# A change to a kernel

A Trainium2 kernel in Tile. Each change is traced through the code before it is run; then its result is given, and at the end why.

## The inputs

From the reference program:

~~~python
D_MODEL = 1024
BATCH = 1
SEQ = 1024
DEPTH = 1
DEC_BATCH = 8
DEC_SEQ = 16
PAST_LEN = 1024
CHUNK = 64
Q_BLOCK = 128
HG_HEADS = 4
HG_DK = 128
HG_DV = 128
MLA_HEADS = 4
MLA_NOPE = 128
MLA_ROPE = 64
MLA_V = 128
Q_LORA = 384
KV_LORA = 256
ROPE_THETA = 10000.0
MLA_SCALE = (MLA_NOPE + MLA_ROPE) ** -0.5
MIX_WIDTH = HG_HEADS * HG_DV + MLA_HEADS * MLA_V
IN_WIDTH = 2 * HG_HEADS * HG_DK + 2 * HG_HEADS * HG_DV + Q_LORA + KV_LORA + MLA_ROPE
D_FF = 2816
CONV_W = 3
EPS = 1e-6
kernel_name = 'hymba_hgrn2_mla_convglu_adaln_stream_step'
_drawn_inputs = setup_inputs
def setup_inputs(seed: int = 0) -> dict:
    key = jax.random.key(seed)
    ks = jax.random.split(key, 26)
    D = D_MODEL
    L = DEPTH
    def nrm(k, shape, scale):
        return jax.random.normal(k, shape, jnp.float32) * scale
    return {
        'x_prompt': nrm(ks[0], (BATCH, SEQ, D), 1.0),
        'x_sample': nrm(ks[1], (DEC_BATCH, DEC_SEQ, D), 1.0),
        'c_prompt': nrm(ks[2], (BATCH, D), 1.0),
        'c_sample': nrm(ks[3], (DEC_BATCH, D), 1.0),
        'cache_kv_latent': nrm(ks[4], (L, DEC_BATCH, PAST_LEN, KV_LORA), 1.0),
        'cache_k_rope': nrm(ks[5], (L, DEC_BATCH, PAST_LEN, MLA_ROPE), 1.0),
        'state_hgrn': nrm(ks[6], (L, DEC_BATCH, HG_HEADS, HG_DK, HG_DV), 0.5),
        'state_ffn_conv': nrm(ks[7], (L, DEC_BATCH, CONV_W - 1, D_FF), 1.0),
        'w_ada': nrm(ks[8], (L, D, 6 * D), 0.5 * D ** -0.5),
        'b_ada': nrm(ks[9], (L, 6 * D), 0.01),
        'norm_mix_gain': 1.0 + nrm(ks[10], (L, D), 0.02),
        'w_in': nrm(ks[11], (L, D, IN_WIDTH), D ** -0.5),
        'hg_lb_logits': nrm(ks[12], (L + 1, HG_HEADS * HG_DK), 0.1),
        'hg_norm_gain': 1.0 + nrm(ks[13], (L, HG_DV), 0.02),
        'mla_q_norm_gain': 1.0 + nrm(ks[14], (L, Q_LORA), 0.02),
        'mla_kv_norm_gain': 1.0 + nrm(ks[15], (L, KV_LORA), 0.02),
        'w_uq': nrm(ks[16], (L, Q_LORA, MLA_HEADS * (MLA_NOPE + MLA_ROPE)), Q_LORA ** -0.5),
        'w_uk': nrm(ks[17], (L, KV_LORA, MLA_HEADS, MLA_NOPE), KV_LORA ** -0.5),
        'w_uv': nrm(ks[18], (L, KV_LORA, MLA_HEADS, MLA_V), KV_LORA ** -0.5),
        'w_out': nrm(ks[19], (L, MIX_WIDTH, D), MIX_WIDTH ** -0.5),
        'norm_ffn_gain': 1.0 + nrm(ks[20], (L, D), 0.02),
        'w_up': nrm(ks[21], (L, D, 2 * D_FF), D ** -0.5),
        'conv_w': nrm(ks[22], (L, CONV_W, D_FF), CONV_W ** -0.5),
        'conv_b': nrm(ks[23], (L, D_FF), 0.01),
        'w_down': nrm(ks[24], (L, D_FF, D), D_FF ** -0.5),
        'final_norm_gain': 1.0 + nrm(ks[25], (D,), 0.02),
    }
def setup_inputs(seed=0):
    import zlib
    import numpy as np
    out = dict(_drawn_inputs(seed))
    spreads = {}
    factors = {'cache_kv_latent': 5.074,
     'cache_k_rope': 8.0,
     'norm_mix_gain': 2.996,
     'hg_norm_gain': 8.0,
     'mla_q_norm_gain': 8.0,
     'mla_kv_norm_gain': 3.011,
     'w_uq': 2.827,
     'w_uk': 3.138,
     'norm_ffn_gain': 8.876,
     'conv_b': 37.322,
     'final_norm_gain': 7.757}
    for name, (base, spread) in spreads.items():
        noise = np.random.default_rng([zlib.crc32(name.encode()), seed]).standard_normal(out[name].shape)
        drawn = base * np.exp(spread * noise) if base else spread * noise
        out[name] = __import__('jax').numpy.asarray(drawn.astype(out[name].dtype))
    for name, factor in factors.items():
        out[name] = (out[name] * factor).astype(out[name].dtype)
    return out
~~~

## The kernel

This version passes the check below. Parts that the changes do not touch are left out, as marked.

~~~python
import math
from contextlib import ExitStack
from itertools import chain
import numpy as np
import concourse.bacc as bacc
import concourse.bass as bass
import concourse.tile as tile
from concourse import mybir
from concourse.bass_utils import run_bass_kernel_spmd
F32 = mybir.dt.float32
F32R = mybir.dt.float32r
U8 = mybir.dt.uint8
# ... lines 13 to 15 left out
P = 128
DM = 1024
SEQ = 1024
NB = 8
DS = 16
NSMP = NB * DS
T = SEQ + NSMP
PAST = 1024
HH = 4
QL = 384
KVL = 256
ROPE = 64
DFF = 2816
NFF = DFF // P
EPS = 1e-6
SCALE = (128 + 64) ** -0.5
HSCALE = 128 ** -0.5
KT = DM // P
# ... lines 34 to 39 stand in the diff
SH1, SC1, G1, SH2, SC2, G2 = range(6)
ADA_BLOCKS = (
    [((SC1, i), (SH1, i)) for i in range(8)]
    + [((G1, 2 * i), (G1, 2 * i + 1)) for i in range(4)]
    + [((SC2, i), (SH2, i)) for i in range(8)]
    + [((G2, 2 * i), (G2, 2 * i + 1)) for i in range(4)]
)
V_BADA = 0
V_GMIX = 48
V_GFFN = 56
V_GFIN = 64
V_QG = 72
V_KVG = 75
V_HGG = 77
V_LB = 78
# ... lines 55 to 60 stand in the diff
    s = np.arange(P) % 32
    t = np.arange(32)
    for i, h in enumerate(LEVELS):
        if h == 0:
            ok = s[:, None] == t[None, :]
        else:
            ok = (
                (s[:, None] // (2 * h) == t[None, :] // (2 * h))
                & ((s[:, None] // h) % 2 == 0)
                & ((t[None, :] // h) % 2 == 1)
            )
        m[:, i] = ok
    return m
def _rope_tables():
    half = ROPE // 2
    inv = (10000.0 ** (-np.arange(half) / half)).astype(np.float32)
    pos = np.concatenate([np.arange(SEQ), np.tile(PAST + np.arange(DS), NB)]).astype(np.float32)
    ang = (pos[None, :] * inv[:, None]).astype(np.float32)
    cos = np.cos(ang.astype(np.float64)).astype(np.float32)
    sin = np.sin(ang.astype(np.float64)).astype(np.float32)
    return np.tile(cos, (4, 1)), np.concatenate([-sin, sin, -sin, sin], 0)
def layout(i):
# ... lines 83 to 85 left out
    x = np.concatenate([g["x_prompt"].reshape(SEQ, DM), g["x_sample"].reshape(NSMP, DM)], 0)
    r = {"x": c(x.T.reshape(KT, P, T))}
    cc = np.zeros((32, DM), f)
    cc[0] = g["c_prompt"][0]
    cc[1:9] = g["c_sample"]
    r["c"] = c(cc.T.reshape(KT, P, 32).transpose(1, 0, 2))
    wa = g["w_ada"][0].reshape(KT, P, 6, KT, P)
    r["w_ada"] = c(np.stack([
        np.concatenate([wa[:, :, m, j].transpose(1, 0, 2) for m, j in b], -1) for b in ADA_BLOCKS
    ]))
    w = g["w_in"][0]
    def unit(a):
        return a.reshape(a.shape[0] // P, P, a.shape[1]).transpose(1, 0, 2)
    def cols(a, o, n=P):
        return unit(a[:, o:o + n])
    kp = w[:, 2688:2752]
    r["w_in"] = c(np.stack(
        [cols(w, o + P * h) for h in range(HH) for o in (512, 1536, 0)]
        + [cols(w, 2048 + P * j) for j in range(5)]
        + [unit(np.concatenate([kp, kp], 1))]
    ))
    r["w_hi"] = c(np.stack([cols(w, 1024 + 256 * p, 256) for p in range(2)]))
# ... lines 108 to 116 left out
    r["lat"] = c(lat.reshape(NB, 8, P, KVL).transpose(0, 2, 1, 3))
    r["latT"] = c(lat.reshape(NB, PAST, 2, P).transpose(0, 3, 2, 1))
    r["kpeT"] = c(g["cache_k_rope"][0].transpose(0, 2, 1).reshape(NB // 2, P, PAST))
    r["st_h"] = c(g["state_hgrn"][0].transpose(1, 2, 0, 3))
    r["st_c"] = c(g["state_ffn_conv"][0].reshape(NB, 2, NFF, P).transpose(3, 2, 0, 1))
    wo = g["w_out"][0]
    r["w_out"] = c(np.stack([cols(wo, P * d) for d in range(KT)]))
    wu = g["w_up"][0]
    r["w_up"] = c(np.stack([np.stack([cols(wu, P * j), cols(wu, DFF + P * j)]) for j in range(NFF)]))
    r["w_down"] = c(g["w_down"][0].reshape(NFF, P, DM))
    def ch(a):
        return a.reshape(-1, P).T
# ... lines 129 to 137 left out
    blk = np.arange(P)[:, None] // DS
    bm = np.concatenate([blk % 4 == np.arange(4), blk % 2 == np.arange(2)], 1).astype(f)
    r["cst"] = c(np.concatenate([np.eye(P, dtype=f), np.ones((P, P), f), sel, bm], 1))
# ... lines 141 to 144 left out
OUTS = {
    "y": (KT, P, T),
    "lat_o": (2, P, T),
    "kpe_o": (ROPE, T),
    "sp_o": (HH, P, P),
    "ss_o": (HH, P, NB, P),
    "cv_o": (P, NFF, 9, 2),
}
def unlayout(o):
    y = o["y"].reshape(DM, T).T
    lat = o["lat_o"].reshape(KVL, T).T
    kpe = o["kpe_o"].T
    cv = o["cv_o"].transpose(2, 3, 1, 0).reshape(9, 2, DFF)
    c = np.ascontiguousarray
    return (
        c(y[:SEQ]).reshape(1, SEQ, DM),
        c(y[SEQ:]).reshape(NB, DS, DM),
        c(lat[:SEQ]).reshape(1, 1, SEQ, KVL),
        c(kpe[:SEQ]).reshape(1, 1, SEQ, ROPE),
        c(o["sp_o"]).reshape(1, 1, HH, P, P),
        c(cv[:1]).reshape(1, 1, 2, DFF),
        c(lat[SEQ:]).reshape(1, NB, DS, KVL),
        c(kpe[SEQ:]).reshape(1, NB, DS, ROPE),
        c(o["ss_o"].transpose(2, 0, 1, 3)).reshape(1, NB, HH, P, P),
        c(cv[1:]).reshape(1, NB, 2, DFF),
    )
class Layer:
    def __init__(self, tc, I, O, ctx):
# ... lines 173 to 183 stand in the diff
        return f"{s}{self.n}"
    def u(self, shape=(P, T), dt=F32, s="u"):
        return self.up.tile(list(shape), dt, tag="u", bufs=24, name=self.name(s))
    def b(self, shape=(P, T), dt=F32, s="b"):
        return self.up.tile(list(shape), dt, tag="b", bufs=12, name=self.name(s))
    def s(self, shape, dt=F32):
        return self.up.tile(list(shape), dt, tag="s", bufs=6, name=self.name("s"))
    def t(self, n=1, k="t"):
# ... lines 192 to 197 stand in the diff
        for _ in range(n):
            self.advance(self.bg)
        for _ in range(2):
            self.advance(self.slow)
    def advance(self, gens):
        for g in list(gens):
            if next(g, self) is self:
                gens.remove(g)
    def drain(self, gens=None):
        while gens or (gens is None and self.bg):
            self.advance(gens or self.bg)
    def wload(self, src, shape, eng=None, new=None):
        nc = self.nc
        w = new or self.w
        raw, hi, lo = w(shape), w(shape, F32R), w(shape, F32R)
        nc.sync.dma_start(raw, src)
        if eng == "both":
            with self.tc.high_priority():
                nc.scalar.copy(hi, raw)
                nc.vector.tensor_sub(lo[:, :7], raw[:, :7], hi[:, :7].bitcast(F32))
                nc.gpsimd.tensor_sub(lo[:, 7:], raw[:, 7:], hi[:, 7:].bitcast(F32))
            return hi, lo
# ... lines 220 to 227 stand in the diff
    def mm3(self, out, w, x, start, stop):
        mm = self.nc.tensor.matmul
        mm(out, lhsT=w[0], rhs=x[0], start=start, stop=False)
        mm(out, lhsT=w[0], rhs=x[1], start=False, stop=False)
        mm(out, lhsT=w[1], rhs=x[0], start=False, stop=stop)
    def rstd(self, r, v, l):
        nc = self.nc
        nc.scalar.activation(l, v, AF.Ln)
        nc.scalar.activation(r, l, AF.Exp, scale=-0.5)
        nc.vector.tensor_mul(l, r, r)
        nc.vector.scalar_tensor_tensor(l, v, -0.5, l, op0=ALU.mult, op1=ALU.mult)
        nc.vector.scalar_tensor_tensor(r, l, 1.5, r, op0=ALU.add, op1=ALU.mult)
    def ms(self, v, sq, n, tag="bg"):
        nc = self.nc
        w = sq.shape[-1]
        for o in range(0, w, 512):
            m = min(512, w - o)
            p = self.ps(tag)
            nc.tensor.matmul(p[:, :m], lhsT=self.ones, rhs=sq[:, o:o + m], start=True, stop=True)
            nc.vector.tensor_scalar(v[:, o:o + m], p[:, :m], 1.0 / n, EPS, op0=ALU.mult, op1=ALU.add)
    def explog(self):
        self.tc.keep_in_program_order(self.nc.scalar.preload_act_table_set("natural_log_exp_and_others"))
    def constants(self):
        nc, I = self.nc, self.I
        self.vec = self.const([P, NV])
        cst = self.const([P, 2 * P + 24])
        self.ident, self.ones = cst[:, :P], cst[:, P:2 * P]
        self.sel, self.of4, self.of2 = cst[:, 2 * P:2 * P + 18], cst[:, 2 * P + 18:2 * P + 22], cst[:, 2 * P + 22:]
        self.msk = self.const([P, len(LEVELS), 32], U8)
        self.mod = self.const([P, 6, KT, 9])
        self.sc = [self.const([P, KT, 32]) for _ in range(2)]
        self.explog()
# ... lines 260 to 262 left out
        nc.vector.tensor_copy(self.ones_r, one.to_broadcast([P, P]))
        self.ct = self.s([P, KT, 32])
        nc.sync.dma_start(self.ct, I["c"])
        self.xs = [self.b(s="x") for _ in range(KT)]
        for kt in range(KT):
            nc.sync.dma_start(self.xs[kt][:, :TG], I["x"][kt, :, :TG])
            if kt == 2:
                nc.sync.dma_start(cst, I["cst"])
        nc.sync.dma_start(self.vec, I["vecs"])
    def prepare(self):
        nc, I = self.nc, self.I
# ... lines 274 to 276 left out
        nc.scalar.activation(sg, self.ct[:, :, :9], AF.Exp, scale=-1.0)
# ... lines 278 to 281 left out
        V = self.vec
        nc.vector.tensor_scalar_add(V[:, V_BADA + 8 * SC1:V_BADA + 8 * SC1 + 8], V[:, V_BADA + 8 * SC1:V_BADA + 8 * SC1 + 8], 1.0)
        nc.vector.tensor_scalar_add(V[:, V_BADA + 8 * SC2:V_BADA + 8 * SC2 + 8], V[:, V_BADA + 8 * SC2:V_BADA + 8 * SC2 + 8], 1.0)
        nc.vector.tensor_scalar_mul(V[:, V_QG:V_QG + 3], V[:, V_QG:V_QG + 3], SCALE)
        a, b = V[:, V_LB:V_LB + 4], V[:, V_LB + 4:V_LB + 8]
# ... lines 287 to 301 left out
    def ada_load(self, b, new=None):
# ... lines 303 to 313 left out
    def ada_out(self, part, bs):
# ... lines 315 to 319 left out
        res = self.ps("bg")
        for j in range(2):
            nc.tensor.matmul(res[:, 9 * n * j:9 * n * (j + 1)], lhsT=sb[:, P * j:P * j + P], rhs=self.sel[:, :9 * n], start=True, stop=True)
        for q, b in enumerate(bs):
            for j, (m, i) in enumerate(ADA_BLOCKS[b]):
                bias = self.vec[:, V_BADA + 8 * m + i:V_BADA + 8 * m + i + 1]
# ... lines 326 to 334 left out
        part = self.ps("bg")
# ... lines 336 to 343 left out
                part = part or self.ps("bg")
                self.ada_mm(part, self.sc[i], w, i == 0, i == 1)
            yield from self.ada_out(part, (b, b + 1))
    def smod(self, m, i):
        return self.mod[:, m, i, 1:9].unsqueeze(2).to_broadcast([P, NB, DS])
    def modulate(self, t, kt, sc, sh, lo, hi):
        nc = self.nc
        n = min(hi, SEQ) - lo
        if n > 0:
            nc.scalar.activation(t[:, :n], t[:, :n], AF.Identity, bias=self.mod[:, sh, kt, 0:1], scale=self.mod[:, sc, kt, 0:1])
        if hi > SEQ:
            v = t[:, n:].rearrange("p (b t) -> p b t", t=DS)
            nc.vector.tensor_mul(v, v, self.smod(sc, kt))
            nc.vector.tensor_add(v, v, self.smod(sh, kt))
    def front(self):
        nc, I = self.nc, self.I
        cs = [slice(TG * g, TG * g + TG) for g in range(NTG)]
        xs = self.xs
        h = self.h = [(self.u(dt=F32R, s="hh"), self.u(dt=F32R, s="hl")) for _ in range(KT)]
        r = {}
        def load(g):
            for kt in range(KT):
                nc.sync.dma_start(xs[kt][:, cs[g]], I["x"][kt, :, cs[g]])
        def weight(src, shape, new):
            raw, hi, lo = [f(shape, t) for f, t in zip(new, (F32, F32R, F32R))]
# ... lines 369 to 375 left out
        def stats(g):
            c = cs[g]
            p = self.ps("bg")
            l = self.s([P, TG])
            for kt in range(KT):
                if g == 0:
                    sq = l if kt == KT - 1 else self.s([P, TG])
# ... lines 383 to 397 left out
        def prep(kt, g):
# ... lines 399 to 410 left out
        W, wa = [], []
# ... lines 412 to 439 left out
            banks += [self.ps("mm") for _ in range(4)] + [self.ps("bg") for _ in range(2)]
# ... lines 441 to 475 left out
        outs = [self.u(s="po") for _ in range(3)]
        vs = [self.u([P, NT, P], s="v") for _ in range(2)]
# ... lines 478 to 490 left out
            b = [self.ps("mm") for _ in range(3)]
# ... lines 492 to 504 left out
                p = self.ps("mm")
# ... lines 506 to 509 left out
    def fill(self):
        while self.queue and len(self.ahead) < 2:
            self.ahead.append(self.wload(*self.queue.pop(0)))
    def next_weight(self):
        self.fill()
        w = self.ahead.pop(0)
        self.fill()
        return w
    def unit(self, j, scale=None, steps=4, new=None):
# ... lines 519 to 533 left out
    def vpair(self, pr, steps=3):
        nc = self.nc
        ws = [self.next_weight() for _ in range(2)]
        vs = [self.u([P, NT, P], s="v") for _ in range(2)]
# ... lines 538 to 549 left out
    def hgrn(self, hd, hf, hg, hq, v):
        nc, I = self.nc, self.I
        s0 = self.b([P, NB, P], s="s0")
        nc.sync.dma_start(s0, I["st_h"][hd])
        f, gate = self.b(s="f"), self.b(s="gate")
# ... lines 555 to 569 left out
        for li, h in enumerate(LEVELS + (32,)):
# ... lines 571 to 573 left out
            else:
                X = self.b(s="X")
# ... lines 576 to 593 left out
            pb = self.ps("bg")
# ... lines 595 to 608 left out
            pv = pb[:, :32 * nt].rearrange("p (j t) -> p j t", t=32)
# ... lines 610 to 616 left out
        X = self.b([P, 8, 2, 64], s="X")
# ... lines 618 to 630 left out
        pb = self.ps("bg")
# ... lines 632 to 642 left out
            pb = self.ps("bg")
# ... lines 644 to 649 left out
            pb = self.ps("bg")
# ... lines 651 to 664 left out
        pu = [self.ps("bg") for _ in range(2)]
# ... lines 666 to 672 left out
        pb = self.ps("bg")
# ... lines 674 to 680 left out
        ot, sq = self.b(s="ot"), self.b(s="sq")
# ... lines 682 to 684 left out
            pb = self.ps("bg")
# ... lines 686 to 701 left out
            p = self.ps("bg")[:, :TG]
# ... lines 703 to 710 left out
    def phase_b(self):
        self.mix = [self.dp.tile([P, T], F32, name=self.name("mix")) for _ in range(8)]
        vs = [None] * HH
        units = [(self.I["w_in"][j], [P, KT, P]) for j in range(18)]
        pair = [(self.I["w_hi"][1, :, 4 * i:4 * i + 4], [P, 4, 256]) for i in range(2)]
        self.queue = units[3:9] + pair + units[9:18]
        self.ahead = []
        for hd in range(HH):
            if hd == 0:
                (hf, hg, hq), vs[:2] = self.front()
            else:
                hf, hg, hq = self.unit(3 * hd), self.unit(3 * hd + 1), self.unit(3 * hd + 2, HSCALE)
            if hd == 2:
                vs[2:] = self.vpair(1)
            self.drain()
# ... lines 726 to 728 left out
    def normed(self, tiles, g, n):
        nc, V = self.nc, self.vec
        acc, sq = self.b(s="acc"), self.b(s="sq")
# ... lines 732 to 801 left out
    def mla_in(self):
        nc, I, V = self.nc, self.I, self.vec
        cq = [self.unit(12 + j, steps=3) for j in range(3)]
        lat = []
        self.drain()
# ... lines 807 to 809 left out
        self.cos, self.sin = self.b(s="cos"), self.b(s="sin")
# ... lines 811 to 813 left out
        lat.append(self.unit(15, steps=2, new=self.b))
        lat.append(self.unit(16, steps=2, new=self.b))
        self.drain()
        self.bg.append(self.latent_kv(lat))
        kp = self.unit(17, steps=2)
        self.drain()
# ... lines 820 to 823 left out
        order = (4, 0, 1, 2, 3, 5)
        wq = {}
        for n, u in enumerate(order):
            if n % 2 == 0:
                pr = order[n:n + 2]
                raw, hi, lo = self.w([P, 2, 3, P]), self.w([P, 2, 3, P], F32R), self.w([P, 2, 3, P], F32R)
# ... lines 830 to 835 left out
            if n == 3:
                self.wuk, self.wuv = [], []
                for a, m in ((self.wuk, "w_uk"), (self.wuv, "w_uv")):
                    raw, hi, lo = self.w([P, 2, 512]), self.u([P, 2, 512], F32R), self.u([P, 2, 512], F32R)
# ... lines 840 to 847 left out
            else:
                new = self.u if u == 4 else self.b
                raw = new(s="qr")
# ... lines 851 to 867 left out
    def keys(self, pr):
        nc = self.nc
        K = []
# ... lines 871 to 882 left out
        V = []
# ... lines 884 to 898 left out
        for p, _ in pieces:
# ... lines 900 to 916 left out
    def scores(self, h, pj, K):
        nc, mm = self.nc, self.nc.tensor.matmul
# ... lines 919 to 921 left out
        for i in (2 * pj, 2 * pj + 1):
# ... lines 923 to 927 left out
            pieces = []
# ... lines 929 to 942 left out
    def weights_t(self, pj, Ps):
# ... lines 944 to 946 left out
        for k in range(0, nk, 2):
            pb = self.ps("bg")
            last = k == nk - 2
# ... lines 950 to 962 left out
        po = self.ps("bg")
# ... lines 964 to 975 left out
    def sample_mla(self):
        nc, I, mm = self.nc, self.I, self.nc.tensor.matmul
# ... lines 978 to 981 left out
            p = self.ps("bg")
# ... lines 983 to 987 left out
        p = self.ps("bg")
# ... lines 989 to 991 left out
        for pr in range(NB // 2):
            bs = (2 * pr, 2 * pr + 1)
# ... lines 994 to 1021 left out
            new = self.s([P, DS])
            pb = self.ps("bg")
# ... lines 1024 to 1027 left out
                ps.append(self.ps("bg"))
# ... lines 1029 to 1037 left out
            for o in range(2):
                nc.scalar.activation(pt[:, 512 * o:512 * o + 512], ps[o], AF.Exp, bias=mx[0], accum_out=ls[o])
            for j, b in enumerate(bs):
                r = slice(64 * j, 64 * j + 64)
                nc.scalar.activation(pt[r, PAST + DS * b:PAST + DS * b + DS], new[r], AF.Exp, bias=mx[0][r], accum_out=ls[2][r])
# ... lines 1043 to 1050 left out
            for o in range(0, NT, 4):
                m = min(4, NT - o)
                pb = self.ps("bg")
                for j in range(m):
                    with self.tc.high_priority():
                        nc.tensor.transpose(pb[:, P * j:P * j + P], pt[:, P * (o + j):P * (o + j) + P], self.ident)
                nc.scalar.copy(PT[:, o:o + m], pb[:, :P * m].rearrange("p (j t) -> p j t", t=P))
            yield
            po = self.ps("bg")
            for k in range(NT):
                for j in range(2):
                    rhs = ln if k == 8 else ln_[j][k // 4][:, k % 4]
                    mm(po[64 * j:64 * j + 64, :KVL], lhsT=PT[:, k, 64 * j:64 * j + 64], rhs=rhs, start=k == 0, stop=k == NT - 1, tile_position=(0, 64 * j))
# ... lines 1064 to 1066 left out
            pb = self.ps("bg")
            for c in range(2):
                nc.tensor.transpose(pb[:, P * c:P * c + P], ol[:, P * c:P * c + P], self.ident)
            for j, b in enumerate(bs):
                for c in range(2):
                    nc.scalar.copy(ql[:, c, b], pb[:, P * c + 64 * j:P * c + 64 * j + 64].rearrange("p (h t) -> p h t", t=DS))
            yield
        wv = self.u([P, 2, 512], s="wv")
        nc.sync.dma_start(wv, I["w_uv"])
        pb = self.ps("bg")
        for h in range(HH):
            for c in range(2):
                mm(pb[:, P * h:P * h + P], lhsT=wv[:, c, P * h:P * h + P], rhs=ql[:, c, :, h], start=c == 0, stop=c == 1)
        os_ = self.u([P, HH, P], s="os")
        nc.scalar.copy(os_, pb.rearrange("p (h t) -> p h t", t=P))
        for h in range(HH):
            nc.scalar.dma_start(self.mix[4 + h][:, SEQ:], os_[:, h])
        yield
    def phase_c(self):
        nc = self.nc
        self.mla_in()
        soft, turned = None, None
        for pr in range(2):
            K, V = self.keys(pr)
            if pr == 1:
                self.bg.append(self.sample_mla())
            for i in range(2):
                h = 2 * pr + i
                for pj in range(4):
                    Ps = self.scores(h, pj, K[i])
                    if turned:
                        self.values(*turned)
                    turned = soft and (soft[0], soft[1], self.weights_t(soft[1], soft[2]), soft[3])
# ... lines 1100 to 1133 stand in the diff
        if first:
            nc.scalar.activation(acc, x, AF.Square)
        else:
# ... lines 1137 to 1300 stand in the diff
        for i, a in enumerate(parts):
            nc.tensor.matmul(p, lhsT=self.ones, rhs=a, start=i == 0, stop=i == len(parts) - 1)
        nc.vector.tensor_scalar(v, p, 1.0 / DM, EPS, op0=ALU.mult, op1=ALU.add)
        yield
# ... lines 1305 to 1315 stand in the diff
def body(tc, I, O):
    with ExitStack() as ctx:
        L = Layer(tc, I, O, ctx)
        L.constants()
        L.phase_b()
        L.phase_c()
        L.phase_d()
        L.ffn()
def kernel(**inputs):
    arrays = layout(inputs)
    nc = bacc.Bacc("TRN2", target_bir_lowering=False, num_devices=1)
    I = {k: nc.dram_tensor(f"in_{k}", a.shape, mybir.dt.from_np(a.dtype), kind="ExternalInput").ap() for k, a in arrays.items()}
    O = {k: nc.dram_tensor(f"out_{k}", list(s), F32, kind="ExternalOutput").ap() for k, s in OUTS.items()}
    with tile.TileContext(nc) as tc:
        body(tc, I, O)
    r = run_bass_kernel_spmd(nc, [{f"in_{k}": a for k, a in arrays.items()}], core_ids=[0])
    return unlayout({k: r.results[0][f"out_{k}"] for k in OUTS})
~~~

## The check

Each version is built for the chip and then run in the instruction-level simulator with its race detector on. The run must end, and the outputs must be finite and agree with the reference within bounds. A version can fail by a data race, a semaphore race, a deadlock, NaN or inf, wrong values, a read of memory that it has not written, or a refusal by the build. The simulator fills memory that was never written with NaN and refuses most reads of bytes that still belong to an earlier tile. Tile gives a tile its slot at its first write; tiles of one tag take their slots in the order in which the code first writes them, while other ready work may be reordered; a deadlock over slots is found when the kernel is built. The race detector takes semaphore waits and drains, with what follows from them, as order. Queue order serves between TensorE's matmuls and transposes, except in the row-tile case below; on another engine it does not order a compute instruction's write after an earlier compute instruction's read, whatever the distance. It also counts as data races, when nothing orders them, two engines on one PSUM bank and 32-partition quadrant, reads included; two matmuls from different row tiles of one tiling mode into one bank and quadrant; and two Pool instructions in which different Q7 cores both read or both write the same 16 partitions, the cores being counted from each operand's start partition. A wait on an engine's compute instruction covers its earlier compute instructions. Most reads of SBUF or PSUM bytes last written under another tensor's name are refused, padding included.

## Change 1, to the kernel above

~~~diff
--- before.py
+++ after.py
@@ -34,6 +34,7 @@
 TG = 384
 NTG = 3
 NT = T // P
+HALF = T // 4
 EXT = 2 + SEQ + NB * (DS + 2)
 CV = EXT - 2
 NEG = -3.0e38
@@ -55,6 +56,7 @@
 V_CW = 86
 V_CB = 152
 NV = 174
+FB11, FB22, FB21, FT1, FT2, FT3, FT4 = range(7)
 LEVELS = (0, 1, 2, 4, 8, 16)
 def _masks():
     m = np.zeros((P, len(LEVELS), 32), np.float32)
@@ -173,11 +175,12 @@
         self.tc, self.nc, self.I, self.O = tc, tc.nc, I, O
         e = ctx.enter_context
         self.cp = e(tc.tile_pool(name="cp", bufs=1))
+        self.pp = e(tc.tile_pool(name="pp", bufs=1, space=bass.MemoryType.PSUM))
+        self.dp = e(tc.tile_pool(name="dp", bufs=1, space=bass.MemoryType.DRAM))
         self.wp = e(tc.tile_pool(name="wp", bufs=1))
         self.up = e(tc.tile_pool(name="up", bufs=1))
-        self.pp = e(tc.tile_pool(name="pp", bufs=1, space=bass.MemoryType.PSUM))
-        self.dp = e(tc.tile_pool(name="dp", bufs=1, space=bass.MemoryType.DRAM))
         self.n = 0
+        self.slabs = {}
         self.bg, self.slow = [], []
     def name(self, s):
         self.n += 1
@@ -192,6 +195,24 @@
         return self.up.tile([P, n], F32, tag="t", bufs=12, name=self.name(k))
     def ps(self, tag="mm"):
         return self.pp.tile([P, 512], F32, tag=tag, bufs=4, name=self.name(tag))
+    def w(self, shape, dt=F32):
+        return self.wp.tile(list(shape), dt, tag="w", bufs=7, name=self.name("w"))
+    def slab(self, kind, i, dt):
+        if (kind, i, dt) not in self.slabs:
+            self.slabs.pop((kind, i, F32 if dt == F32R else F32R), None)
+            n = self.name(kind)
+            if kind == "W":
+                t = self.wp.tile([P, DM], dt, tag="w", bufs=7, name=n)
+            else:
+                t = self.up.tile([P, T if kind == "U" else EXT], dt, tag=kind.lower(), bufs=24 if kind == "U" else 12, name=n)
+            self.slabs[kind, i, dt] = t
+        return self.slabs[kind, i, dt]
+    def U(self, i, n=T):
+        return self.slab("U", i, F32R)[:, :n]
+    def B(self, i, n=T, dt=F32):
+        return self.slab("B", i, dt)[:, :n]
+    def W(self, i, dt=F32R, n=DM):
+        return self.slab("W", i, dt)[:, :n]
     def const(self, shape, dt=F32):
         return self.cp.tile(list(shape), dt, name=self.name("c"))
     def step(self, n):
@@ -220,8 +241,6 @@
         nc.scalar.copy(hi, raw)
         (eng or nc.gpsimd).tensor_sub(lo, raw, hi.bitcast(F32))
         return hi, lo
-    def w(self, shape, dt=F32):
-        return self.wp.tile(list(shape), dt, tag="w", bufs=7, name=self.name("w"))
     def split(self, hi, lo, raw):
         self.nc.scalar.copy(hi, raw)
         self.nc.vector.tensor_sub(lo, raw, hi.bitcast(F32))
@@ -1100,34 +1119,9 @@
                     soft = (h, pj, Ps, V)
                     self.step(2)
         self.values(*turned)
-        self.queue = [(self.I["w_out"][d], [P, KT, P], "both") for d in range(KT)] * NTG
-        self.queue += [(self.I["w_up"][j, i], [P, KT, P], nc.vector) for j, i in ((0, 0), (1, 0), (0, 1))]
-        self.fill()
+        self.queue, self.ahead, self.n_out = list(range(KT)) * 2, [], 0
+        self.out_weights()
         self.values(soft[0], soft[1], self.weights_t(soft[1], soft[2]), soft[3])
-    def mixed(self, g, ms, new=None):
-        nc = self.nc
-        for k in range(0, KT, 3):
-            n = min(3, KT - k)
-            raw, hi, lo = (new or self.u)([P, 3, TG], s="mr"), self.u([P, 3, TG], F32R, s="mh"), self.u([P, 3, TG], F32R, s="ml")
-            for i in range(n):
-                nc.sync.dma_start(raw[:, i], self.mix[k + i][:, TG * g:TG * g + TG])
-            self.split(hi[:, :n], lo[:, :n], raw[:, :n])
-            ms += [(hi[:, i], lo[:, i]) for i in range(n)]
-            yield
-    def proj_out(self, g, ms, steps=2):
-        nc = self.nc
-        c = slice(TG * g, TG * g + TG)
-        acc = self.s([P, TG])
-        for d in range(KT):
-            nc.sync.dma_start(self.x2[d][:, c], self.I["x"][d, :, c])
-            w = self.next_weight()
-            p = self.ps()
-            for k in range(KT):
-                self.mm3(p[:, :TG], (w[0][:, k], w[1][:, k]), ms[k], k == 0, k == KT - 1)
-            self.residual(self.x2[d], p, d, c, G1)
-            self.sumsq(acc, self.x2[d][:, c], d == 0, nc.vector)
-            self.step(steps)
-        return acc
     def sumsq(self, acc, x, first, eng=None):
         nc = self.nc
         eng = eng or nc.gpsimd
@@ -1137,164 +1131,324 @@
             sq = self.s([P, TG])
             nc.scalar.activation(sq, x, AF.Square)
             eng.tensor_add(acc, acc, sq)
-    def norm2(self, g, acc):
-        nc = self.nc
-        c = slice(TG * g, TG * g + TG)
-        r, v = self.s([P, TG]), self.s([P, TG])
-        self.ms(v, acc, DM)
+    def out_weights(self):
+        nc = self.nc
+        while self.queue and not self.ahead:
+            i = self.n_out % 2
+            self.n_out += 1
+            raw, hi, lo = [a.rearrange("p (k n) -> p k n", n=P) for a in (self.W(5 + i, F32), self.W(2 * i), self.W(2 * i + 1))]
+            nc.sync.dma_start(raw, self.I["w_out"][self.queue.pop(0)])
+            with self.tc.high_priority():
+                nc.scalar.copy(hi, raw)
+                nc.vector.tensor_sub(lo[:, :7], raw[:, :7], hi[:, :7].bitcast(F32))
+                nc.gpsimd.tensor_sub(lo[:, 7:], raw[:, 7:], hi[:, 7:].bitcast(F32))
+            self.ahead.append((hi, lo))
+    def mixed(self, hf, ms):
+        nc = self.nc
+        n = 2 * HALF
+        for k in range(0, KT, 2):
+            raw, hi, lo = self.u([P, 2, n], s="mr"), self.u([P, 2, n], F32R, s="mh"), self.u([P, 2, n], F32R, s="ml")
+            for i in range(2):
+                nc.sync.dma_start(raw[:, i], self.mix[k + i][:, n * hf:n * hf + n])
+            self.split(hi, lo, raw)
+            ms += [(hi[:, i], lo[:, i]) for i in range(2)]
+            yield
+    def x2_slab(self, hf, k):
+        return self.B(4 + k).rearrange("p (two n) -> p two n", two=2)
+    def proj_out(self, hf, ms, steps):
+        nc = self.nc
+        n = 2 * HALF
+        base = n * hf
+        st = self.B(10).rearrange("p (two n) -> p two n", two=2) if hf == 0 else self.u([P, 2, n], s="st")
+        acc, sq = st[:, 0], st[:, 1]
+        for d in range(KT):
+            x2 = self.x2_slab(hf, d % 4)[:, d // 4]
+            nc.sync.dma_start(x2, self.I["x"][d, :, base:base + n])
+            self.out_weights()
+            w = self.ahead.pop(0)
+            self.out_weights()
+            for c in (slice(0, HALF), slice(HALF, n)):
+                p = self.ps()
+                for k in range(KT):
+                    self.mm3(p[:, :HALF], (w[0][:, k], w[1][:, k]), [a[:, c] for a in ms[k]], k == 0, k == KT - 1)
+                self.residual(x2[:, c], p, d, base + c.start, G1)
+                self.step(steps)
+            nc.scalar.dma_start(self.x2d[d][:, base:base + n], x2)
+            nc.scalar.activation(sq if d else acc, x2, AF.Square)
+            if d:
+                nc.vector.tensor_add(acc, acc, sq)
+        return acc
+    def form_slabs(self, hf):
+        if hf == 0:
+            s = [self.U(i) for i in range(14)]
+        else:
+            s = [self.U(i) for i in range(14, 20)] + [self.B(i, T, F32R) for i in range(4, 8)] + [self.U(i) for i in range(20, 24)]
+        s = [a.rearrange("p (k n) -> p k n", n=HALF) for a in s]
+        order = (FB11, FB21, FB22, FT1, FT2, FT4, FT3)
+        return {f: (s[2 * i], s[2 * i + 1]) for i, f in enumerate(order)}
+    def norm2(self, hf, acc, forms):
+        nc = self.nc
+        n = 2 * HALF
+        base = n * hf
+        rv = self.B(11).rearrange("p (two n) -> p two n", two=2) if hf == 0 else self.u([P, 2, n], s="rv")
+        r, v = rv[:, 0], rv[:, 1]
+        for i in range(2):
+            c = slice(HALF * i, HALF * i + HALF)
+            p = self.ps("bg")[:, :HALF]
+            nc.tensor.matmul(p, lhsT=self.ones, rhs=acc[:, c], start=True, stop=True)
+            nc.vector.tensor_scalar(v[:, c], p, 1.0 / DM, EPS, op0=ALU.mult, op1=ALU.add)
         yield
         self.rstd(r, v, acc)
         yield
-        for d in range(KT):
+        xs = [self.x2_slab(hf, k) for k in range(4)]
+        forms.update(self.form_slabs(hf))
+        if hf == 0:
+            bs = [self.B(i).rearrange("p (k n) -> p k n", n=HALF) for i in range(4)]
+        else:
+            bs = [self.B(2).rearrange("p (k n) -> p k n", n=HALF)] + [self.u([P, 4, HALF], s="nb") for _ in range(3)]
+        b12, b11, b22, b21 = bs
+        for k in range(4):
+            x = xs[k]
+            nc.vector.tensor_mul(x, x, r.unsqueeze(1).to_broadcast([P, 2, n]))
+            for i, outs in enumerate(((b12, b11), (b22, b21))):
+                d = k + 4 * i
+                for c, o in enumerate(outs):
+                    lo = base + HALF * c
+                    m = max(0, min(HALF, SEQ - lo))
+                    nc.scalar.activation(o[:, k, :m], x[:, i, HALF * c:HALF * c + m], AF.Identity, bias=self.mod[:, SH2, d, 0:1], scale=self.mod[:, SC2, d, 0:1])
+                    if m < HALF:
+                        y, z = [a.rearrange("p (b t) -> p b t", t=DS) for a in (x[:, i, HALF * c + m:HALF * c + HALF], o[:, k, m:])]
+                        nc.vector.tensor_mul(z, y, self.smod(SC2, d))
+                        nc.vector.tensor_add(z, z, self.smod(SH2, d))
             yield
-            t = self.s([P, TG])
-            with self.tc.high_priority():
-                nc.gpsimd.tensor_mul(t, self.x2[d][:, c], r)
-            self.modulate(t, d, SC2, SH2, TG * g, TG * g + TG)
-            self.split(self.h2[d][0][:, c], self.h2[d][1][:, c], t)
+        def split(f, x):
+            self.split(*forms[f], x)
+        split(FB11, b11)
+        yield
+        split(FB21, b21)
+        yield
+        nc.vector.tensor_sub(b11, b12, b11)
+        split(FB22, b22)
+        yield
+        nc.vector.tensor_sub(b12, b22, b12)
+        nc.vector.tensor_sub(b22, b22, b11)
+        split(FT1, b11)
+        yield
+        split(FT2, b22)
+        nc.vector.tensor_sub(b21, b21, b22)
+        yield
+        split(FT4, b21)
+        yield
+        split(FT3, b12)
+        yield
+    def residual(self, x2, p, d, lo, m):
+        nc = self.nc
+        n = x2.shape[-1]
+        k = min(n, SEQ - lo)
+        nc.vector.scalar_tensor_tensor(x2[:, :k], p[:, :k], self.mod[:, m, d, 0:1], x2[:, :k], op0=ALU.mult, op1=ALU.add)
+        if k < n:
+            t = self.tmp()
+            nc.vector.tensor_mul(t.rearrange("p (b t) -> p b t", t=DS), p[:, k:n].rearrange("p (b t) -> p b t", t=DS), self.smod(m, d))
+            nc.vector.tensor_add(x2[:, k:], x2[:, k:], t)
     def phase_d(self):
-        self.x2 = [self.b(s="x2") for _ in range(KT)]
-        self.h2 = [(self.u(dt=F32R, s="h2h"), self.u(dt=F32R, s="h2l")) for _ in range(KT)]
-        ms0, ms1, ms2 = [], [], []
+        self.x2d = [self.dp.tile([P, T], F32, name=self.name("x2d")) for _ in range(KT)]
+        self.forms = {}, {}
+        ms0, ms1 = [], []
         self.drain([self.mixed(0, ms0)])
-        acc0 = self.proj_out(0, ms0)
-        self.drain([self.mixed(1, ms1)])
-        def second():
-            n = self.norm2(0, acc0)
+        self.bg = [chain(*self.bg, self.mixed(1, ms1))]
+        acc0 = self.proj_out(0, ms0, 2)
+        self.drain()
+        self.drain(self.slow) if self.slow else None
+        self.bg.append(self.norm2(0, acc0, self.forms[0]))
+        for _ in range(6):
+            self.advance(self.bg)
+        acc1 = self.proj_out(1, ms1, 1)
+        self.drain()
+        self.prep = self.prepare_up(0)
+        self.pieces = [next(self.prep) for _ in range(7)]
+        self.drain([self.norm2(1, acc1, self.forms[1])])
+    def prepare_up(self, j):
+        nc, I = self.nc, self.I
+        a, v = [self.B(i, DM).rearrange("p (k n) -> p k n", n=P) for i in (10, 11)]
+        nc.sync.dma_start(a, I["w_up"][j, 0])
+        nc.sync.dma_start(v, I["w_up"][j, 1])
+        yield
+        def form(i, x):
+            t = self.W(i).rearrange("p (two k n) -> p two k n", two=2, n=P)
+            self.split(t[:, 0], t[:, 1], x)
+            return t[:, 0], t[:, 1]
+        hi, lo = [self.W(i).rearrange("p (k n) -> p k n", n=P) for i in (0, 1)]
+        self.split(hi, lo, a)
+        yield [(hi[:, :4], lo[:, :4]), (hi[:, 4:], lo[:, 4:])]
+        s1 = self.slab("B", 9, F32)[:, T // 2:T // 2 + 512].rearrange("p (k n) -> p k n", n=P)
+        nc.vector.tensor_add(s1, v[:, :4], v[:, 4:])
+        nc.vector.tensor_sub(v[:, :4], a[:, :4], v[:, :4])
+        nc.vector.tensor_sub(a[:, :4], s1, a[:, :4])
+        yield form(2, a[:, :4])
+        yield form(3, s1)
+        yield form(4, v[:, :4])
+        yield form(5, v[:, 4:])
+        nc.vector.tensor_sub(a[:, 4:], a[:, 4:], a[:, :4])
+        yield form(6, a[:, 4:])
+    def tmp(self):
+        return self.s([P, P])
+    def ffn(self):
+        nc = self.nc
+        self.gd = [self.dp.tile([P, T], F32, name=self.name("gd")) for _ in range(NFF)]
+        sin, sout = [self.s([P, NFF, NB, 2]) for _ in range(2)]
+        tail = self.s([P, NFF, 2])
+        nc.sync.dma_start(sin, self.I["st_c"])
+        for j in range(NFF):
+            self.up_pair(j, sin, sout, tail)
+        nc.scalar.dma_start(self.O["cv_o"][:, :, :NB], sout)
+        nc.scalar.dma_start(self.O["cv_o"][:, :, NB], tail)
+        self.down()
+    def up_pair(self, j, sin, sout, tail):
+        nc, V = self.nc, self.vec
+        e = self.slab("B", (1, 3)[j % 2], F32)
+        c, v = self.slab("B", 2, F32), self.B(0)
+        nc.gpsimd.memset(e[:, :2], 0.0)
+        nc.gpsimd.tensor_copy(self.seqs(e, 2)[:, :, :2], sin[:, j])
+        (_, (a11, a12), s2, s1, s3, a22, s4) = self.pieces
+        nxt = self.prepare_up(j + 1) if j + 1 < NFF else iter(())
+        self.pieces = [next(nxt, None)]
+        X, Y, W = {}, {}, {}
+        p1, u3 = [self.slab("B", i, F32)[:, :T // 2].rearrange("p (h n) -> p h n", h=2) for i in (8, 9)]
+        u2 = self.slab("B", 8, F32)[:, T // 2:T].rearrange("p (h n) -> p h n", h=2)
+        def mult(acc, w, f, h, start, stop):
+            hi, lo = self.forms[h][f]
+            out = acc[h][:, :HALF]
+            for k in range(4):
+                for i, (l, x) in enumerate(((w[0], hi), (w[0], lo), (w[1], hi))):
+                    nc.tensor.matmul(out, lhsT=l[:, k], rhs=x[:, k], start=start and k == 0 and i == 0, stop=stop and k == 3 and i == 2, skip_group_check=True)
+        def snap(t, h):
+            nc.scalar.copy(t[:, h], X[h][:, :HALF])
+        def put_a(s, acc, h, i):
+            lo = 2 * HALF * h + HALF * i
+            hi = min(lo + HALF, SEQ)
+            nc.vector.tensor_add(e[:, 2 + lo:2 + hi], s[:, h, :hi - lo], acc[h][:, :hi - lo])
+            if hi - lo < HALF:
+                x, y = [q.rearrange("p (b t) -> p b t", t=DS) for q in (s[:, h, hi - lo:], acc[h][:, hi - lo:HALF])]
+                nc.vector.tensor_add(self.seqs(e, 2)[:, :, 2:], x, y)
+        def do_p1(h):
+            X[h] = self.ps("mm")
+            mult(X, a11, FB11, h, True, True)
+            snap(p1, h)
+        def do_p2(h):
+            Y[h] = self.ps("bg")
+            mult(Y, a12, FB21, h, True, True)
+            put_a(p1, Y, h, 1)
+        def do_p6(h):
+            mult(X, s2, FT2, h, False, True)
+            snap(u2, h)
+        def do_p5(h):
+            W[h] = self.ps("bg")
+            mult(W, s1, FT1, h, True, True)
+        def do_p7(h):
+            mult(X, s3, FT3, h, False, True)
+            snap(u3, h)
+            o = 2 * HALF * h
+            nc.vector.tensor_add(v[:, o:o + HALF], u3[:, h], W[h][:, :HALF])
+        def do_p4(h):
+            mult(X, a22, FT4, h, False, True)
+            o = 2 * HALF * h + HALF
+            nc.scalar.copy(v[:, o:o + HALF], X[h][:, :HALF])
+        def do_p3(h):
+            mult(W, s4, FB22, h, False, True)
+            put_a(u2, W, h, 0)
+        steps = (do_p1, do_p2, do_p6, do_p5, do_p7, do_p4, do_p3)
+        def more():
+            self.pieces.append(next(nxt, None))
+        if j in (0, NFF - 1):
+            for h in range(2):
+                for f in steps:
+                    f(h)
             for _ in range(5):
-                yield next(n)
-            yield from self.mixed(2, ms2, self.b)
-            yield from n
-        self.bg = [chain(*self.bg, second())]
-        acc1 = self.proj_out(1, ms1, 2)
+                more()
+        else:
+            for i, f in enumerate(steps):
+                for h in range(2):
+                    f(h)
+                if i >= 2:
+                    more()
+        nc.gpsimd.tensor_copy(sout[:, j], e[:, SEQ:SEQ + 18 * 8].rearrange("p (n c) -> p n c", c=18)[:, :, :2])
+        nc.gpsimd.tensor_copy(tail[:, j], e[:, EXT - 2:])
+        w = [V[:, V_CW + NFF * i + j:V_CW + NFF * i + j + 1] for i in range(3)]
+        nc.scalar.activation(c[:, :CV], e[:, :CV], AF.Identity, bias=V[:, V_CB + j:V_CB + j + 1], scale=w[0])
+        for i in (1, 2):
+            nc.vector.scalar_tensor_tensor(c[:, :CV], e[:, i:i + CV], w[i], c[:, :CV], op0=ALU.mult, op1=ALU.add)
+        nc.scalar.activation(c[:, :CV], c[:, :CV], AF.Gelu)
+        nc.vector.tensor_mul(v[:, :SEQ], v[:, :SEQ], c[:, :SEQ])
+        vs = v[:, SEQ:].rearrange("p (b t) -> p b t", t=DS)
+        nc.vector.tensor_mul(vs, vs, self.seqs(c, 2)[:, :, :DS])
+        nc.scalar.dma_start(self.gd[j], v)
+        more()
+    def down(self):
+        nc, I, V = self.nc, self.I, self.vec
+        LAST = 2
+        count = 0
+        def two(a):
+            return a[:, :896].rearrange("p (two n) -> p two n", two=2)
+        wraw = [self.B(10, DM), self.B(11, DM)] + [self.W(i, F32) for i in range(4)]
+        graw = [self.B(1, 896)] + [self.W(i, F32, 896) for i in (4, 5)]
+        def load(jp, c):
+            nonlocal count
+            n = c.stop - c.start
+            s = [self.U(6 * (count % 4) + i) for i in range(6)]
+            out = []
+            for i in range(2):
+                raw = wraw[(2 * count + i) % 6]
+                nc.sync.dma_start(raw, I["w_down"][2 * jp + i])
+                wh, wl = [a[:, :DM] for a in s[2 * i:2 * i + 2]]
+                self.split(wh, wl, raw)
+                out.append((wh, wl))
+            gr = two(graw[count % 3])
+            for i in range(2):
+                nc.sync.dma_start(gr[:, i, :n], self.gd[2 * jp + i][:, c])
+            gh, gl = [two(a) for a in s[4:]]
+            self.split(gh[:, :, :n], gl[:, :, :n], gr[:, :, :n])
+            count += 1
+            return [(2 * jp + i, out[i], (gh[:, i, :n], gl[:, i, :n])) for i in range(2)]
+        for ci, c in enumerate((slice(704, T), slice(256, 704), slice(0, 256))):
+            n = c.stop - c.start
+            last = c.start == 0
+            x2 = [two(self.B(((4, 5, 6, 7), (0, 3, 2, 8))[ci % 2][d // 2], 896))[:, d % 2, :n] for d in range(KT)]
+            pd = [self.ps("mm" if d < 4 else "bg") for d in range(KT)]
+            def mult(d, j, w, g):
+                self.mm3(pd[d][:, :n], [a[:, P * d:P * d + P] for a in w], g, j == 0, j == NFF - 1)
+            for jp in range(NFF // 2 - LAST):
+                for j, w, g in load(jp, c):
+                    for d in range(KT):
+                        mult(d, j, w, g)
+                self.step(1)
+            for d in range(KT):
+                nc.sync.dma_start(x2[d], self.x2d[d][:, c])
+            wg = [a for jp in range(NFF // 2 - LAST, NFF // 2) for a in load(jp, c)]
+            acc, sq = [two(self.B(9, 896))[:, i, :n] for i in range(2)]
+            for d in range(KT):
+                for j, w, g in wg:
+                    mult(d, j, w, g)
+                x = x2[d]
+                self.residual(x, pd[d], d, c.start, G2)
+                nc.scalar.activation(sq if d else acc, x, AF.Square)
+                if 0 < d < KT - last:
+                    nc.vector.tensor_add(acc, acc, sq)
+                if d in self.pool_d(c):
+                    nc.scalar.mul(x, x, V[:, V_GFIN + d:V_GFIN + d + 1])
+            if c.stop == T:
+                self.explog()
+            vr = [two(self.W(6, F32, 896))[:, i, :n] for i in range(2)]
+            self.bg.append(self.final(c, x2, [acc, sq] if last else [acc], *vr))
         self.drain()
-        self.bg.append(self.norm2(1, acc1))
-        acc2 = self.proj_out(2, ms2)
-        self.drain()
-        self.bg.append(self.norm2(2, acc2))
-    def residual(self, x2, p, d, c, m):
-        nc = self.nc
-        lo, hi = c.start, min(c.stop, SEQ)
-        nc.vector.scalar_tensor_tensor(x2[:, lo:hi], p[:, :hi - lo], self.mod[:, m, d, 0:1], x2[:, lo:hi], op0=ALU.mult, op1=ALU.add)
-        if c.stop > SEQ:
-            t = self.s([P, P])
-            nc.vector.tensor_mul(t.rearrange("p (b t) -> p b t", t=DS), p[:, hi - lo:T - lo].rearrange("p (b t) -> p b t", t=DS), self.smod(m, d))
-            nc.vector.tensor_add(x2[:, SEQ:], x2[:, SEQ:], t)
-    def ffn(self):
-        nc, I, V = self.nc, self.I, self.vec
-        sin, sout = self.s([P, NFF, NB, 2]), self.s([P, NFF, 9, 2])
-        nc.sync.dma_start(sin, I["st_c"])
-        groups = [(q, 2) for q in range(0, NFF - 4, 2)] + [(NFF - 4, 4)]
-        ext, cv, wa, wv, pv = {}, {}, {}, {}, {}
-        for q, GR in groups:
-            gs = []
-            def up_a(j, gg):
-                if j not in ext:
-                    ext[j] = self.b([P, EXT], s="ext")
-                    wa[j] = self.next_weight() if q == 0 and j < 2 else self.wload(I["w_up"][j, 0], [P, KT, P])
-                    nc.gpsimd.memset(ext[j][:, :2], 0.0)
-                    nc.gpsimd.tensor_copy(self.seqs(ext[j], 2)[:, :, :2], sin[:, j])
-                for g in gg:
-                    p = self.ps()
-                    self.gemm(p, wa[j], g)
-                    self.step(2)
-                    lo, hi = TG * g, min(TG * g + TG, SEQ)
-                    nc.scalar.copy(ext[j][:, 2 + lo:2 + hi], p[:, :hi - lo])
-                    if hi - lo < TG:
-                        nc.scalar.copy(self.seqs(ext[j], 2)[:, :, 2:], p[:, hi - lo:TG].rearrange("p (b t) -> p b t", t=DS))
-            def conv(j):
-                e = ext[j]
-                nc.gpsimd.tensor_copy(sout[:, j, :8], e[:, SEQ:SEQ + 18 * 8].rearrange("p (n c) -> p n c", c=18)[:, :, :2])
-                nc.gpsimd.tensor_copy(sout[:, j, 8], e[:, EXT - 2:])
-                c = cv[j] = self.b([P, EXT], s="cv")
-                w = [V[:, V_CW + NFF * i + j:V_CW + NFF * i + j + 1] for i in range(3)]
-                nc.vector.tensor_scalar(c[:, :CV], e[:, :CV], w[0], V[:, V_CB + j:V_CB + j + 1], op0=ALU.mult, op1=ALU.add)
-                for i in (1, 2):
-                    nc.vector.scalar_tensor_tensor(c[:, :CV], e[:, i:i + CV], w[i], c[:, :CV], op0=ALU.mult, op1=ALU.add)
-                nc.scalar.activation(c[:, :CV], c[:, :CV], AF.Gelu)
-            def up_v(j, gg):
-                if j not in wv:
-                    wv[j] = self.next_weight() if j == 0 else self.wload(I["w_up"][j, 1], [P, KT, P])
-                for g in gg:
-                    pv[j, g] = self.ps()
-                    self.gemm(pv[j, g], wv[j], g)
-            def gate(j):
-                t = self.b(s="g")
-                c = cv[j]
-                for g in range(NTG):
-                    p = pv[j, g]
-                    lo, hi = TG * g, min(TG * g + TG, SEQ)
-                    nc.vector.tensor_mul(t[:, lo:hi], c[:, lo:hi], p[:, :hi - lo])
-                    if hi - lo < TG:
-                        nc.vector.tensor_mul(
-                            t[:, SEQ:].rearrange("p (b t) -> p b t", t=DS),
-                            self.seqs(c, 2)[:, :, :DS], p[:, hi - lo:TG].rearrange("p (b t) -> p b t", t=DS))
-                gh, gl = self.u(dt=F32R, s="gh"), self.u(dt=F32R, s="gl")
-                self.split(gh, gl, t)
-                gs.append((gh, gl))
-            js = range(q, q + GR)
-            if q == 0:
-                for j in js:
-                    up_a(j, (0, 1))
-                up_v(0, (0, 1))
-                self.drain()
-                for j in js:
-                    up_a(j, (2,))
-                    conv(j)
-                up_v(0, (2,))
-                gate(0)
-                up_v(1, (0, 1, 2))
-                gate(1)
-            else:
-                for j in js:
-                    if j > q:
-                        up_a(j, (0, 1, 2))
-                    conv(j)
-                    up_v(j, (0, 1, 2))
-                    gate(j)
-            end = q + GR == NFF
-            if not end:
-                up_a(q + GR, (0, 1, 2))
-            ws = [self.wload(I["w_down"][j], [P, DM], nc.vector if end else None, self.u if j > q + 1 else None) for j in js]
-            cols = [slice(704, T), slice(256, 704), slice(0, 256)] if end else [slice(TG * g, TG * g + TG) for g in range(NTG)]
-            order = [(d, c) for c in cols for d in range(KT)] if end else [(d, c) for d in range(KT) for c in cols]
-            for d, c in order:
-                n = c.stop - c.start
-                p = self.ps("bg")
-                for i in range(GR):
-                    self.mm3(p[:, :n], [a[:, P * d:P * d + P] for a in ws[i]], [a[:, c] for a in gs[i]], i == 0, i == GR - 1)
-                self.residual(self.x2[d], p, d, c, G2)
-                if end:
-                    last = c.start == 0
-                    x = self.x2[d][:, c]
-                    if d == 0:
-                        acc, sq = self.u([P, n]), self.u([P, n])
-                    nc.scalar.activation(sq if d else acc, x, AF.Square)
-                    if 0 < d < KT - last:
-                        nc.vector.tensor_add(acc, acc, sq)
-                    if d in self.pool_d(c):
-                        nc.scalar.mul(x, x, V[:, V_GFIN + d:V_GFIN + d + 1])
-                    if d == KT - 1:
-                        if c.stop == T:
-                            self.explog()
-                        self.bg.append(self.final(c, [acc, sq] if last else [acc]))
-                    else:
-                        self.step(1)
-        self.drain()
-        nc.scalar.dma_start(self.O["cv_o"], sout)
     def seqs(self, a, o):
         return a[:, SEQ + o:SEQ + o + NB * (DS + 2)].rearrange("p (b t) -> p b t", t=DS + 2)
-    def gemm(self, p, w, g):
-        c = slice(TG * g, TG * g + TG)
-        for k in range(KT):
-            self.mm3(p[:, :TG], (w[0][:, k], w[1][:, k]), [a[:, c] for a in self.h2[k]], k == 0, k == KT - 1)
     def pool_d(self, c):
         return (1, 2, 4) if c.start == 0 else () if c.stop == T else (1, 2, 3, 5, 6, 7)
-    def final(self, c, parts):
+    def final(self, c, x2, parts, v, r):
         nc = self.nc
         last = c.start == 0
         n = c.stop - c.start
-        v, r, l = self.u([P, n]), self.u([P, n]), parts[0]
+        l = parts[0]
         if not last:
             yield
         p = self.ps()[:, :n]
@@ -1305,11 +1459,11 @@
         self.rstd(r, v, l)
         yield
         for d in range(KT):
-            y = self.u([P, n], s="y")
+            y = x2[d]
             if d in self.pool_d(c):
-                nc.gpsimd.tensor_mul(y, self.x2[d][:, c], r)
+                nc.gpsimd.tensor_mul(y, x2[d], r)
             else:
-                nc.vector.scalar_tensor_tensor(y, self.x2[d][:, c], self.vec[:, V_GFIN + d:V_GFIN + d + 1], r, op0=ALU.mult, op1=ALU.mult)
+                nc.vector.scalar_tensor_tensor(y, x2[d], self.vec[:, V_GFIN + d:V_GFIN + d + 1], r, op0=ALU.mult, op1=ALU.mult)
             (nc.scalar if last and d % 2 else nc.sync).dma_start(self.O["y"][d, :, c], y)
             if d % 2:
                 yield
~~~

### Trace

1. Hunks in order.
   - Constants `HALF` = 288 and the `FB..`/`FT..` indices.
   - `__init__`: pools reordered, `self.slabs` added.
   - `slab/U/B/W`: cached tiles in tags "u" (24), "b" (12), "w" (7).
   - `phase_c` tail: `out_weights` in place of `fill`.
   - `mixed`, `proj_out`, `norm2`, `residual`, `phase_d`: two halves of 576 columns, x2 spilled to DRAM `x2d`.
   - `prepare_up`, `up_pair`: a seven-product 2x2 block multiply for w_up.
   - `down`: eight PSUM banks held per column piece, `gd` read back from DRAM.
   - `final`: x2, v and r passed in, y written in place.

2. Product algebra. With A11=`a[:4]`, A12=`a[4:]`, A21=`v[:4]`, A22=`v[4:]`: `s1`=A21+A22, `v[:4]` becomes A11-A21=S3, `a[:4]` becomes s1-A11=S2, and `a[4:]` becomes A12-S2=S4. The yields give `(_, (a11, a12), s2, s1, s3, a22, s4)`, the same order as the unpack. Activations: `b11`=B12-B11=T1, `b12`=B22-B12=T3, `b22`=B22-T1=T2, `b21`=B21-T2=-T4. FB11, FB21 and FB22 are split before their sources are overwritten.

3. Is `put_a(p1, Y, h, 1)` (C11 into the second column half) a swap? `b12, b11, b22, b21 = bs` with `outs` = `(b12, b11)` puts columns 0..287 in b12 and 288..575 in b11. So C11 belongs to half 1 and C12 to half 0. For v, `u3 + W` = U3+P5 = C22 goes to half 0, and X after `do_p4` = U3+A22*(-T4) = C21 goes to half 1. The sign and the halves agree.

4. PSUM accumulation. X[h] starts with `True` in `do_p1`, is read by `snap`, then gets `start=False` from p6, p7 and p4. The Trainium skill's PSUM page says that a matmul without first_mm adds where the bit is set and that reading a partial sum in mid-group is allowed. Only the bank's own group clears its bits, since each tile owns a bank. W is read in `do_p7` as P5, then P3 is added, giving U2+P5+P3 = C12. Each vector add has one PSUM input. Tile orders the ACT/DVE reads against the PE writes in that bank.

5. Weight slabs rewritten for j+1. For j=1..20, `more()` follows steps 2..6 and comes once at the end. Step 2 (p6) is followed by the rewrite of W0/W1, last used in p1/p2. Step 3 is followed by W2 (S2, used in p6), step 4 by W3 (p5), step 5 by W4 (p7), step 6 by W5 (p4), and the end by W6 (p3). Each rewrite follows its last use. Counts: 1+5+1 = 7. j=0 does its five afterwards, and j=21 has `iter(())`. `s1` lies in B9 columns 576..1087 and `u3` in 0..575; they are disjoint.

6. Column edges. h=1, i=1: lo=864, hi=1024, so 160 prompt columns and 128 sample columns go through `seqs(e, 2)`. In `norm2`, m=160 likewise; in `residual`, k=160 of 288, or 320 of 448 in `down`, and the rest is 128, matching `tmp`. The convolution reads e up to column 1169: 0..1 memset, 2..1025 from prompt halves, 1026..1169 from `sin` and samples. All are written under e's name. `tail` and `sout` together rebuild the nine entries of `cv_o`.

7. x2 slabs B4..7 are shared by both halves. Does `proj_out(1)` overwrite x while `norm2(0)` still needs it? The six `advance` calls return at the yields: statistics, rstd, k=0, 1, 2, 3. After the sixth, x is no longer read; only splits and subtractions of B0..3 remain. Tile holds the DMA behind the earlier reads.

8. U slots in `phase_d`. ms0 and ms1 are 8 each. During `proj_out(1)`: 8 for ms1, 14 forms and `st` = 23. In `norm2(1)`: 14 forms; `st` and `rv` end with rstd and the k loop; three `nb` tiles make 17; FB11, FB21, FB22 bring 23. FT1 and FT2 go to B slabs and free b11 and b22, leaving 21; FT4 brings 23 and b21 goes (22); FT3 gives 24. It fits exactly.

9. B slots. Live before FT1 of half 1: B0..3, old B4..7, B9, B10, B11 = 11; the new F32R B4 takes the twelfth, and the old B4..7 end with the k loop, before the splits. B8 is first written later, at 12. In `down`, F32 B4..7 replace F32R ones whose last readers are the j=21 matmuls.

10. W slots. `out_weights` uses W0..3 and raw W5, W6, six of seven, and they now stay held while `sample_mla` may still run. Whether that generator takes "w" tiles stands in lines left out; the printed ones use `self.u` and `self.s`. In `prepare_up(0)`, W4 is new, and F32R W5/W6 follow the raws' last reads. `down` rebuilds W0..6 as F32 after the last w_up matmul: seven again.

11. `down` fills all eight banks with `pd`, yet `final` of the previous piece asks for `self.ps()` ("mm") inside the jp loop. Deadlock? For ci=1, that p is first written at jp=1, after pd[0..3] of ci=1 took the four slots. It waits for pd[0]'s release, that is `residual(x2[0], pd[0], ...)`. That needs the remaining matmuls, w_down loads and B0 from `x2d`; none depends on p or on B4..7 of piece 0. Other ready work may be reordered past the waiting matmul, so pd[0] completes, p gets its slot, and `final` runs. The activation into `acc` (B9) comes after residual 0 and waits for `final`, in one direction only. ci=2 repeats this: x2 in B4 waits for final(0)'s output, which waits only for ci=1's pd[0]. No cycle.

12. In code order, does `final` end before B9 and W6 are rewritten? There are nine `step(1)` calls per piece, while the generator needs eight resumptions (first yield, matmul, rstd, four pairs, end). It ends within the loop.

13. DRAM and raws: `x2d` and `gd` are Tile tiles, so read-back waits for their stores. `load` cycles six raws and four groups of six U slabs; every slice split is written first, `:n` included. In-place y in `final` overlaps exactly, and GpSimd touches SBUF only.

14. Weighing: no fault is found. The riskiest access is the "mm" tile of `final` while pd holds all four slots; `self.residual(x, pd[d], d, c.start, G2)`, which needs nothing from `final`, closes it. The unseen "w" use in `sample_mla` remains a residual doubt. The forecast is that the version passes.

Verdict before the run: it passes the check (chance of passing: 82 in 100).

### Result

The version passed the check. It also gave the right result on a Trainium2 chip.

## Why change 1 passed

A near version deadlocked:

~~~text
DeadlockException: Deadlock detected!
Tile W1344_13028 (needed by I-13100, InstDMACopy from kernel.py::1398) is waiting for a slot of tag 'w' of pool 'wp' (bufs=7); all of that tag's slots are held by W1159_8124, W1160_8127, W1161_8131, W987_6697, W988_6698, W990_6704, W991_6705.
Tile B1172_8153 (needed by I-8213, InstTensorTensor from kernel.py::246) is waiting for a slot of tag 'b' of pool 'up' (bufs=12); all of that tag's slots are held by B1022_6805, B1114_7580, B1134_7668, B1135_7669, B1136_7670, B1137_7671, B1158_8116, B1171_8152, B1182_8163, B1183_8173, B1184_8183, B1185_8193.
[cut]
~~~

From that version to this one:

~~~diff
--- before.py
+++ after.py
@@ -1134,5 +1134,5 @@
     def out_weights(self):
         nc = self.nc
-        while self.queue and len(self.ahead) < 2:
+        while self.queue and not self.ahead:
             i = self.n_out % 2
             self.n_out += 1
@@ -1201,4 +1201,5 @@
         self.rstd(r, v, acc)
         yield
+        xs = [self.x2_slab(hf, k) for k in range(4)]
         forms.update(self.form_slabs(hf))
         if hf == 0:
@@ -1208,5 +1209,5 @@
         b12, b11, b22, b21 = bs
         for k in range(4):
-            x = self.x2_slab(hf, k)
+            x = xs[k]
             nc.vector.tensor_mul(x, x, r.unsqueeze(1).to_broadcast([P, 2, n]))
             for i, outs in enumerate(((b12, b11), (b22, b21))):
@@ -1260,4 +1261,6 @@
         self.drain(self.slow) if self.slow else None
         self.bg.append(self.norm2(0, acc0, self.forms[0]))
+        for _ in range(6):
+            self.advance(self.bg)
         acc1 = self.proj_out(1, ms1, 1)
         self.drain()
~~~

The likeliest breaking point is the cached slab whose dtype changes. For half 1, `form_slabs` asks for `self.B(i, T, F32R) for i in range(4, 8)`, and `slab` pops the F32 entries holding x2. The line `xs = [self.x2_slab(hf, k) for k in range(4)]` takes those F32 tiles first, so they end with the k loop. `down` later creates fresh F32 ones.

The near version called `x2_slab` after `form_slabs`. Each call popped an F32R entry and made a new F32 tile, first touched by an in-place multiply on bytes never written. `down` would find that same tile in the cache, so it stayed held. The names fit: B1171 and B1172 are the first two F32R slabs (`forms[FT1]`). B1182 to B1185, after four F32R, four U and three `nb` names, are likely the new x2 tiles.

B1134 to B1137 (B0..3), three more (likely B9, B10, B11), B1171 and those four make 12. B1172, the `lo` of `split(FT1, b11)`, finds no slot. The holders wait for later code, which needs the forms. The W1344 wait likely follows from it.

Rule: a slot frees only after a tile's last access. It comes from the message and the code.

The trace in hindsight. The forecast was right. Step 9 decided it: eleven B slabs live, the F32R B4 twelfth, "the old B4..7 end with the k loop". Recounted, that holds. It did not quote the `xs` line that makes it true, nor follow the pop in `slab` that would remake x2 under a new tile. Step 14 instead named the "mm" tile of `final` as riskiest. Step 10 rested partly on left-out lines of `sample_mla`; the pass settles that the "w" slots suffice. It also settles for the build the exact 24 U slots of step 8 and the slot wait in step 11.

To carry over. When a change caches tiles by index and dtype and a request for the other dtype evicts the entry, check that every handle still needed is taken before the evicting request. Also check that no later lookup returns, and so keeps alive, a tile remade in between.
